# A change to a kernel

A Trainium2 kernel in raw Bass. Each change is traced through the code before it is run; then its result is given, and at the end why.

## The inputs

From the reference program:

~~~python
D_MODEL = 1024
BATCH = 1
SEQ = 256
DEPTH = 4
N_MIXERS = 3
BLOCK = 128
N_BUCKETS = 32
MAX_DISTANCE = 128
N_BIAS_CH = 16
DA_HEADS = 8
DA_QK_DIM = 64
DA_V_DIM = 2 * DA_QK_DIM
SB_HEADS = 16
SB_DIM = D_MODEL // SB_HEADS
SW_Q_HEADS = 16
SW_KV_HEADS = 4
SW_DIM = 64
SW_WINDOW = 128
D_FF = 2752
CONV_W = 3
EPS = 1e-6
NEG = -1e30
N_A = (DEPTH + 2) // 3
N_B = (DEPTH + 1) // 3
N_C = DEPTH // 3
DEPTH_2 = 1
PLE_DIM = 256
D_POOL = 512
POOL_WINDOWS = (2, 4, 8, 16)
N_POOL_GROUPS = len(POOL_WINDOWS)
POOL_GROUP = D_POOL // N_POOL_GROUPS
D_ATTN = D_MODEL - D_POOL
N_HEADS = 8
HEAD_DIM = D_ATTN // N_HEADS
MOBA_BLOCK = 256
MOBA_TOPK = 3
Q_CHUNK = 32
NUM_BUCKETS = 32
D_FF_2 = 2816
CONV_WIDTH = 3
D_IN = D_POOL + 3 * D_ATTN
_drawn_inputs = setup_inputs
def setup_inputs(seed=0):
    out = dict(first_inputs(seed))
    for name, value in second_inputs(seed + 1).items():
        if name != "x":
            out[name + "_2"] = value
    return out
def setup_inputs(seed=0):
    import zlib
    import numpy as np
    out = dict(_drawn_inputs(seed))
    spreads = {}
    factors = {'sw_sinks': 4.085, 'conv_b_2': 5.066}
    for name, (base, spread) in spreads.items():
        noise = np.random.default_rng([zlib.crc32(name.encode()), seed]).standard_normal(out[name].shape)
        drawn = base * np.exp(spread * noise) if base else spread * noise
        out[name] = __import__('jax').numpy.asarray(drawn.astype(out[name].dtype))
    for name, factor in factors.items():
        out[name] = (out[name] * factor).astype(out[name].dtype)
    return out
~~~

## The kernel

This version passes the check below. Parts that the changes do not touch are left out, as marked.

~~~python
from contextlib import ExitStack
import numpy as np
import concourse.bass as bass
import concourse.mybir as mybir
from concourse.alu_op_type import AluOpType as ALU
F32 = mybir.dt.float32
F32R = mybir.dt.float32r
ACT = mybir.ActivationFunctionType
P = 128
S = 256
QB = 128
D = 1024
DT = D // P
FT = 22
RING = 3
STD = DT * 2 * P
DOWN = FT * P
GATE = STD + 2 * 2 * P
NEG = -1e30
EPS = 1e-6
CAUSAL = QB + S
# ... lines 22 to 32 left out
SIZES = []
# ... lines 34 to 49 left out
def build(nc, xT, w_std, w_down, w_gate, params, consts, lam, onehot, tables, pT, out):
    ctx = ExitStack()
    with ctx:
        def sb(name, shape, dt=F32):
            return ctx.enter_context(nc.sbuf_tensor(name, shape, dt))
        def sem(name):
            return ctx.enter_context(nc.semaphore(name))
        w_raw = sb("w_raw", [P, RING, DOWN])
        w_hi = sb("w_hi", [P, RING, DOWN], F32R)
        w_lo = sb("w_lo", [P, RING, DOWN], F32R)
        x = sb("x", [P, DT, S])
        h_hi = sb("h_hi", [P, DT, S], F32R)
        h_lo = sb("h_lo", [P, DT, S], F32R)
        act_both = sb("act_both", [P, FT, 2, S], F32R)
        act_hi, act_lo = act_both[:, :, 0, :], act_both[:, :, 1, :]
        act_pad = act_both[HALF:P, FT - 1, :, :].rearrange("p a b -> p (a b)")
        par = sb("par", [P, NPAR])
        cst = sb("cst", [P, 4 * P])
        ident, ones = cst[:, 0:P], cst[:, P:2 * P]
        neg_tri, neg_ones = cst[:, 2 * P:3 * P], cst[:, 3 * P:4 * P]
        proj = sb("proj", [P, 5, S])
        vtok = sb("vtok", [P, 2, S])
        tmp = sb("tmp", [P, 12, S])
        sq = sb("sq", [P, 2, 2 * S])
        acc = sb("acc", [P, 2 * S])
# ... lines 75 to 80 stand in the diff
        probT = tmp[:, 6:12, :].rearrange("p a b -> p (a b)").rearrange("p (h m c) -> p h m c", h=2, m=2)
        hf = tmp[:, 4:12, :]
        cgate, cval = tmp[:, 0:3, :], tmp[:, 3:6, :]
        banks = [ctx.enter_context(nc.psum_tensor(f"bank{b}", [P, 2 * S], F32)) for b in range(8)]
# ... lines 85 to 88 left out
        ov = banks[7]
# ... lines 90 to 96 left out
        setup_in = sem("setup_in")
# ... lines 98 to 104 left out
        chain_a = sem("chain_a")
        sq_ready = sem("sq_ready")
        acc_done = sem("acc_done")
# ... lines 108 to 113 stand in the diff
        raw_used = sem("raw_used")
        first_scaled = sem("first_scaled")
        hf_done = sem("hf_done")
# ... lines 117 to 129 left out
        dve_step = sem("dve_step")
# ... lines 131 to 161 left out
        stored = sem("stored")
        vec_dram = nc.dram_tensor("vec_dram", (3, 16, NVEC), F32, kind="Internal")
        def param(name, k=0, width=1):
# ... lines 165 to 180 stand in the diff
            return sum(raw_engine(a, t) == e for a in range(1, app + 1) for t in range(DT if a < app else k + 1))
        first_chunk = [c0 for kind, c0, _ in STAGES if kind in ("da", "sb", "sw", "mix", "up")]
        def slot_of(c0, k):
            return (c0 + k) % RING
        SUMS = {}
# ... lines 186 to 192 stand in the diff
            return name[0:4] == "down"
        def sum_part(name, j):
            if is_single(name):
                return (j, j + 1), (0, S), j % 2
            if j < 3:
                return (2 * j, 2 * j + 2), (0, 2 * S), j % 2
            return (j + 3, j + 4), ((j - 3) * S, (j - 2) * S), 1
        block = ctx.enter_context(nc.Block())
        @block.sync
        def _(sp):
# ... lines 203 to 206 left out
            source = {STD: w_std, DOWN: w_down, GATE: w_gate}
            seen = {STD: 0, DOWN: 0, GATE: 0}
            def load(c, slot, width, row, wait=True):
                if wait:
                    sp.wait_ge(lo_ready, c - RING + 1)
                sp.dma_start(w_raw[:, slot, 0:width], source[width][row]).then_inc(arrived[slot], 16)
            c = 0
            while c < CHUNKS:
                width = SIZES[c]
                n = 1
                while c + n < CHUNKS and SIZES[c + n] == width:
                    n += 1
                row = seen[width]
                k = 0
                if c == 0:
                    for k in range(RING):
                        load(k, k, width, k, wait=False)
                        if k == 0:
                            sp.dma_start(par[:, :], params).then_inc(setup_in, 16)
# ... lines 226 to 232 left out
                while k < n:
                    load(c + k, slot_of(c, k), width, row + k)
                    k += 1
                seen[width] += n
# ... lines 237 to 242 left out
        def _(act):
            def split_hi(c, slot, width, turn):
                act.wait_ge(arrived[slot], turn * 16 + 16)
                act.copy(w_hi[:, slot, 0:width], w_raw[:, slot, 0:width]).then_inc(hi_ready, 1)
# ... lines 247 to 261 left out
            def squares(name, j, source=None):
                (a, b), (to, end), n = sum_part(name, j)
                busy = max(j - 1, 0) if is_single(name) else (0, 0, 1, 3, 0)[j]
                if busy:
# ... lines 266 to 271 stand in the diff
                chained[0] += 1
                ins.then_inc(chain_a, 1)
                act.wait_ge(chain_a, chained[0])
            def rms(norm):
# ... lines 276 to 281 stand in the diff
                    if app and k < DT - 1:
                        act.wait_ge(raw_used, raw_count(app, k) - (app - 1))
                    elif app:
                        act.wait_ge(used, first_chunk[app] + 1)
                    act.copy(h_hi[:, k, :], hf[:, k, :]).then_inc(h_hi_done, 1)
            def raw_high(app, k):
                act.mul(h_hi[:, k, :], x[:, k, :], gain_of(app, k)).then_inc(raw_hi, 1)
# ... lines 289 to 291 left out
            def exps(s_half, slot, sink):
                act.wait_ge(nmax_ready, s_half + 1)
                if sink:
                    act.wait_ge(sink_shift, sink)
                    act.activation(small[:, slot, 4, :], small[:, slot, 4, :], ACT.Exp)
                for m in range(2):
                    for qb, (a, b) in enumerate(((0, QB), (QB, CAUSAL))):
                        n = 2 * m + qb
                        last = act.activation(prob[:, slot, m, a:b], prob[:, slot, m, a:b], ACT.Exp,
                                              bias=small[:, slot, 1, n:n + 1],
                                              accum_out=small[:, slot, 2, n:n + 1])
                last.then_inc(exp_done, 1)
            def copy_probT(s_half, slot, maps):
                act.wait_ge(trans_done, s_half + 1)
                for m in range(maps):
                    last = act.copy(probT[:, slot, m, :], tp[m][:, 0:CAUSAL])
                last.then_inc(probT_done, 1)
            def mix_high(half, tile):
                act.wait_ge(pv_done, half + 1)
                act.copy(act_hi[:, tile, :], ov[:, 0:S]).then_inc(mix_hi, 1)
            def head_squares(half, d_half, slot):
                act.wait_ge(pv_done, half + 1)
                act.copy(u_sb[:, slot, :], ov[:, 0:S]).then_inc(head_out, 1)
                act.wait_ge(head_out, d_half + 1)
                act.activation(u_sb[:, 2 + slot, :], u_sb[:, slot, :], ACT.Square).then_inc(head_sq, 1)
            def head_rms(d_half, slot):
                act.wait_ge(head_stat, d_half + 1)
                act.activation(u_sb[:, 2 + slot, :], tp[1][:, 0:S], ACT.Ln, bias=odd[:, 7:8],
                               scale=1.0 / P).then_inc(head_rstd, 1)
                act.wait_ge(head_rstd, d_half * 2 + 1)
                act.activation(u_sb[:, 2 + slot, :], u_sb[:, 2 + slot, :], ACT.Exp, scale=-0.5)\
# ... lines 323 to 337 left out
            squares("x", 0)
            squares("x", 1)
            act.wait_ge(x_in[1], 16)
            for j in range(2, 5):
                squares("x", j)
            split_hi(0, 0, SIZES[0], 0)
            postponed = []
            def postponed_splits():
                for c0_, k_ in postponed:
                    next_split(c0_, k_)
                postponed.clear()
            half = s_half = d_half = b_half = ffn = app = 0
            layer = 0
            prev = "x"
# ... lines 352 to 358 stand in the diff
                    if c0 == 0:
                        for c in (1, 2):
# ... lines 361 to 366 stand in the diff
                            if k:
                                act.wait_ge(bank_free, RING + c0 + 1)
                                act.wait_ge(used, c0 + k + 1)
# ... lines 370 to 374 left out
                    if kind in ("da", "mix"):
                        first_tile = 0 if kind == "da" else 4
                        maps = 1 if kind == "da" else 2
                        da = kind == "da"
                        def group(i, more):
# ... lines 380 to 388 left out
                            if not more and not da:
                                act.wait_ge(used, at + 1)
                                for g in range(4):
                                    bank = pj[slot_of(g0, g // 2 * 2)]
                                    act.mul(act_hi[:, g, :], bank[:, g % 2 * S:g % 2 * S + S],
                                            param("pool_scale", g)).then_inc(pool_hi, 1)
# ... lines 395 to 518 left out
                elif kind == "wo":
                    name = f"wo{layer}"
                    last_bank = val_bank[slot_of(c0, 3)]
                    def squared(k):
# ... lines 523 to 533 left out
                        (a, b), _, _ = sum_part(name, k)
                        source = (last_bank[:, 0:S] if k == 4 else
                                  pj[slot_of(c0, k)][:, 0:(b - a) * S])
                        squares(name, k, source)
                        done = act.copy(tmp[:, a:b, :].rearrange("p a b -> p (a b)"), source)
                        if k != 3:
                            done.then_inc(bank_free, 1)
                    def raw(*tiles):
                        if layer < 4:
                            for k in tiles:
                                raw_high(app, k)
# ... lines 545 to 561 left out
                    rms(SUMS[name][2])
                    if layer == 4:
                        for j in range(5):
# ... lines 565 to 571 stand in the diff
                    next_split(c0, 3)
                    split_h(app)
                    app += 1
                elif kind == "up":
                    convs = 2 if ffn < 4 else 1
                    def half_step(j, c, slot):
# ... lines 578 to 580 left out
                        act.activation(cgate[:, slot, :], pj[slot][:, 0:S], ACT.Identity, bias=par[:, at + 3:at + 4],
                                       scale=par[:, at + 2:at + 3]).then_inc(conv_init, 2)
# ... lines 583 to 586 left out
                    def step(j, c, slot, split):
# ... lines 588 to 593 left out
                        for v in range(convs):
# ... lines 595 to 598 left out
                            source = u_sb[:, v, :] if isinstance(j, int) and j == 0 else bank[slot][:, 0:S]
                            if isinstance(j, int) and j == 0:
                                act.wait_ge(first_scaled, first_scaled_count(ffn, v))
                            act.activation(to[:, slot, :], source, ACT.Identity,
                                           bias=col(3), scale=col(2)).then_inc(conv_init, 1)
# ... lines 604 to 618 left out
                elif kind == "down":
                    load_tables(EXP_AND_LN)
                    name = f"down{layer}"
                    for k in range(DT):
# ... lines 623 to 646 stand in the diff
                        for k in range(DT):
                            act.wait_ge(hf_done, app * DT + k + 1)
                            act.copy(h_hi[:, k, :], x[:, k, :]).then_inc(h_hi_done, 1)
                        next_split(c0, DT - 1)
                    else:
                        prev = name
                        postponed.append((c0, DT - 1))
                    layer += 1
                else:
                    for k in range(n):
                        act.wait_ge(used, c0 + k + 1)
                        act.activation(tmp[:, 2 * k:2 * k + 2, :].rearrange("p a b -> p (a b)"),
# ... lines 659 to 661 left out
        def _(dve):
            steps = [0]
            def wait_step():
                dve.wait_ge(dve_step, steps[0])
            def split_lo(c, slot, width):
                dve.wait_ge(hi_ready, c + 1)
                dve.tensor_tensor(w_lo[:, slot, 0:width], w_raw[:, slot, 0:width],
                                  w_hi[:, slot, 0:width].bitcast(F32), ALU.subtract).then_inc(lo_ready, 1)
# ... lines 670 to 681 left out
                split_lo(n if i is None else i * RING + n, n % RING, SIZES[n])
            def add_squares(name, j):
# ... lines 684 to 690 stand in the diff
                    terms = [(total, sq[:, n, 0:S]), (total, sq[:, n, S:2 * S])]
                    before = max(2 * j - 1, 0)
                    if j == 0:
                        terms = [(sq[:, n, 0:S], sq[:, n, S:2 * S])]
                for k, (a, b) in enumerate(terms):
                    if SUMS[name][0] + before + k:
                        dve.wait_ge(acc_done, SUMS[name][0] + before + k)
                    if j == 0 and is_single(name):
                        dve.tensor_copy(total, b).then_inc(acc_done, 1)
                    else:
                        dve.tensor_tensor(total, a, b, ALU.add).then_inc(acc_done, 1)
            def normalise(app, norm):
                dve.wait_ge(rstd_done, norm + 1)
# ... lines 704 to 707 left out
                for k in range(DT):
                    dve.scalar_tensor_tensor(hf[:, k, :], x[:, k, :], gain_of(app, k), rstd[:, :],
                                             ALU.mult, ALU.mult).then_inc(hf_done, 1)
# ... lines 711 to 713 left out
            def raw_low(app, k):
                dve.wait_ge(raw_hi, raw_count(app, k))
                dve.scalar_tensor_tensor(h_lo[:, k, :], x[:, k, :], gain_of(app, k), h_hi[:, k, :].bitcast(F32),
                                         ALU.mult, ALU.subtract).then_inc(raw_lo[1], 1)
            def scaled_first(c, to, factors):
                dve.wait_ge(used, c + 1)
                for t, factor in enumerate(factors):
                    last = dve.scalar_tensor_tensor(to[:, t, :], pj[c % RING][:, t * S:t * S + S], factor,
                                                    rstd[:, :], ALU.mult, ALU.mult)
                last.then_inc(bank_free, 1)
            def take_scores(half, s_half, turn, slot, sink):
# ... lines 725 to 727 left out
                for m in range(2):
                    table = (act_hi, act_lo)[m]
                    for qb, (a, b, keys) in enumerate(((0, QB, QB), (QB, CAUSAL, S))):
                        n = 2 * m + qb
                        bias = table[:, 8 + slot, keys - 1::-1].bitcast(F32)
                        last = dve.tensor_tensor_reduce(prob[:, slot, m, a:b], sc[m][:, a:b],
                                                        bias, 1.0, NEG * 10,
                                                        ALU.add, ALU.max, small[:, slot, 0, n:n + 1])
                last.then_inc(scores_taken, 1)
# ... lines 737 to 740 left out
                else:
                    col = param("sinks", 4 * sink, 4)
                    dve.tensor_tensor(small[:, slot, 0, :], small[:, slot, 0, :], col, ALU.max)\
                       .then_inc(dve_step, 1)
# ... lines 745 to 750 left out
            def divide(s_half, slot, sink, base, lam_col=None):
                dve.wait_ge(exp_done, s_half + 1)
                done = 0
                def step(ins):
                    nonlocal done
                    done += 1
                    ins.then_inc(dve_step, 1)
                    dve.wait_ge(dve_step, base + done)
# ... lines 759 to 762 left out
                if lam_col is None:
                    for m in range(2):
                        for qb, (a, b) in enumerate(spans):
                            n = 2 * m + qb
                            last = dve.tensor_scalar(prob[:, slot, m, a:b], prob[:, slot, m, a:b],
                                                     small[:, slot, 3, n:n + 1], None, ALU.mult)
                else:
# ... lines 770 to 774 left out
                    for qb, (a, b) in enumerate(spans):
                        last = dve.scalar_tensor_tensor(prob[:, slot, 0, a:b], prob[:, slot, 0, a:b],
                                                        small[:, slot, 3, qb:qb + 1], prob[:, slot, 1, a:b],
                                                        ALU.mult, ALU.add)
                last.then_inc(probs_done, 1)
                return done
            def add_normed(gain, signal, after=None):
                def scaled(k):
                    dve.scalar_tensor_tensor(tmp[:, k, :], tmp[:, k, :], param(gain, k),
                                             rstd[:, :], ALU.mult, ALU.mult).then_inc(dve_step, 1)
                    steps[0] += 1
                scaled(0)
                for k in range(DT):
                    if k + 1 < DT:
                        scaled(k + 1)
                    dve.wait_ge(dve_step, steps[0] - (1 if k + 1 < DT else 0))
                    dve.tensor_tensor(x[:, k, :], x[:, k, :], tmp[:, k, :], ALU.add).then_inc(signal, 1)
                    if after is not None:
                        after(k)
            def mix_low(half, tile):
                dve.wait_ge(mix_hi, half + 1)
                dve.tensor_tensor(act_lo[:, tile, :], ov[:, 0:S], act_hi[:, tile, :].bitcast(F32),
                                  ALU.subtract).then_inc(mix_lo, 1)
            def head_normed(d_half, slot, da_layer):
                dve.wait_ge(head_rstd, d_half * 2 + 2)
                dve.scalar_tensor_tensor(u_sb[:, slot, :], u_sb[:, slot, :], odd[:, 4 + da_layer:5 + da_layer],
                                         u_sb[:, 2 + slot, :], ALU.mult, ALU.mult).then_inc(head_norm, 1)
            def head_low(half, slot, tile):
                dve.wait_ge(mix_hi, half + 1)
                dve.tensor_tensor(act_lo[:, tile, :], u_sb[:, slot, :], act_hi[:, tile, :].bitcast(F32),
                                  ALU.subtract).then_inc(mix_lo, 1)
# ... lines 806 to 811 stand in the diff
            for j in range(3):
                add_squares("x", j)
            split_lo(0, 0, SIZES[0])
            def first_layer():
# ... lines 816 to 819 left out
                for l in range(2):
                    for a in range(2):
                        dve.tensor_tensor_reduce(tmp[:, 0, 64 * (2 * l + a):64 * (2 * l + a) + 64],
                                                 lam_sb[:, l, 128 * a:128 * a + 64],
                                                 lam_sb[:, l, 128 * a + 64:128 * a + 128], 1.0, 0.0,
                                                 ALU.mult, ALU.add, odd[:, 2 * l + a:2 * l + a + 1])\
                           .then_inc(lam_dots, 1)
                for t in range(3):
                    dve.wait_ge(vec_psum, t + 1)
                    dve.tensor_copy((sq[0:16, 0, 0:NVEC], sq[0:16, 1, 0:NVEC], acc[0:16, 0:NVEC])[t],
                                    banks[3 + t][0:16, 0:NVEC]).then_inc(vec_sb, 1)
                dve.wait_ge(lam_exp, 1)
                for l in range(2):
                    dve.tensor_tensor(odd[:, 2 * l:2 * l + 1], odd[:, 2 * l + 1:2 * l + 2], odd[:, 2 * l:2 * l + 1],
                                      ALU.subtract).then_inc(dve_step, 1)
                    dve.tensor_scalar(odd[:, 4 + l:5 + l], param("subln", l), 1.0 - lambda_init(3 * l), None,
                                      ALU.mult).then_inc(dve_step, 1)
                    steps[0] += 2
                wait_step()
                for l in range(2):
# ... lines 840 to 845 stand in the diff
                for c0_, k_ in postponed:
                    next_split(c0_, k_)
                postponed.clear()
            def sum_behind(name, k):
                for t in (k - 1, k) if k == DT - 1 else (k - 1,):
                    if t >= 0 and raw_engine(app, t):
                        raw_low(app, t)
                if k % 2 and k > 1:
                    add_squares(name, k // 2 - 1)
# ... lines 855 to 857 left out
            prev = "x"
            for kind, c0, n in STAGES:
                if kind in ("da", "sb", "sw", "mix"):
                    groups = 2 if kind == "mix" else 4
                    if c0 == 0:
                        dve.wait_ge(setup_in, 16)
                    normalise(app, SUMS[prev][2])
# ... lines 865 to 870 left out
                    app += 1
                    lead = 0
                    if kind == "mix":
# ... lines 874 to 879 stand in the diff
                        lam_col = odd[:, 2 * da_layer:2 * da_layer + 1] if kind == "da" else None
                        base = steps[0]
                        first_tile = 0 if kind == "da" else 4
                        da = kind == "da"
                        def group(i, more):
# ... lines 885 to 895 left out
                            if not more and not da:
                                dve.wait_ge(pool_hi, 4)
                                for g in range(4):
                                    bank = pj[slot_of(g0, g // 2 * 2)]
                                    last = dve.scalar_tensor_tensor(act_lo[:, g, :], bank[:, g % 2 * S:g % 2 * S + S],
                                                                    param("pool_scale", g),
                                                                    act_hi[:, g, :].bitcast(F32),
                                                                    ALU.mult, ALU.subtract)
                                last.then_inc(bank_free, 1)
# ... lines 905 to 914 left out
                                head_low(q + 1, 1, t + 1)
                            else:
# ... lines 917 to 922 stand in the diff
                            with dve.Fori(0, groups - 1) as i:
                                group(i, True)
# ... lines 925 to 927 left out
                        steps[0] += 2 * per * groups
# ... lines 929 to 933 left out
                    elif kind == "sb":
# ... lines 935 to 980 left out
                elif kind == "wo":
# ... lines 982 to 1011 left out
                    else:
                        dve.wait_ge(rstd_done, SUMS[name][2] + 1)
# ... lines 1014 to 1021 left out
                elif kind == "up":
                    def half_step(j, c, slot):
                        at = j * 8 + PARAM["conv"] + ffn * FT * 8
                        dve.wait_ge(conv_init, (j + ffn * FT) * 2 + 2)
                        dve.scalar_tensor_tensor(cgate[:, slot, 1:S], pj[slot][:, 0:S - 1], par[:, at + 1:at + 2],
                                                 cgate[:, slot, 1:S], ALU.mult, ALU.add).then_inc(conv_part, 3)
                        dve.wait_ge(conv_part, (j + ffn * FT) * 3 + 3)
                        dve.scalar_tensor_tensor(cgate[:, slot, 2:S], pj[slot][:, 0:S - 2], par[:, at:at + 1],
                                                 cgate[:, slot, 2:S], ALU.mult, ALU.add).then_inc(bank_free, 1)
                        next_split(c, 0)
                        dve.wait_ge(gated, j + ffn * FT + 1)
                        dve.tensor_tensor(cval[0:HALF, slot, :], cgate[0:HALF, slot, :], cval[0:HALF, slot, :],
                                          ALU.mult).then_inc(prod_done, 1)
                    def step(j, c, slot, split):
# ... lines 1036 to 1044 left out
                        if first:
                            dve.wait_ge(used, c + 1)
                            for v, bank in enumerate((pj, val_bank)):
                                dve.tensor_tensor(u_sb[:, v, :], bank[slot][:, 0:S], rstd[:, :],
                                                  ALU.mult).then_inc(first_scaled, 1)
                        def source(v):
# ... lines 1051 to 1067 left out
                        if convs == 2:
                            dve.wait_ge(bank_free, c + (RING + 1))
                            dve.tensor_tensor(cval[:, slot, :], cgate[:, slot, :], cval[:, slot, :],
                                              ALU.mult).then_inc(prod_done, 1)
                        else:
                            dve.tensor_tensor(cval[:, slot, :], source(1), cgate[:, slot, :],
                                              ALU.mult).then_inc(bank_free, 1)
# ... lines 1075 to 1083 left out
                elif kind == "down":
                    name = f"down{layer}"
                    for k in range(DT):
                        if layer < 4:
                            dve.wait_ge(used, c0 + k + 1)
                            dve.tensor_tensor(x[:, k, :], pj[slot_of(c0, k)][:, 0:S], x[:, k, :], ALU.add)\
                               .then_inc(x_main, 1)
                            dve.wait_ge(x_main, layer * DT + k + 1)
                            dve.tensor_tensor(x[:, k, :], pj[slot_of(c0, k)][:, S:2 * S], x[:, k, :], ALU.add)\
# ... lines 1093 to 1111 stand in the diff
                        dve.wait_ge(rstd_done, SUMS[name][2] + 1)
                        def low(k):
                            if k % 2:
# ... lines 1115 to 1120 left out
                    else:
                        prev = name
                        postponed.append((c0, DT - 1))
                    layer += 1
                else:
                    for k in range(n):
                        next_split(c0, k)
                        both = tmp[:, 2 * k:2 * k + 2, :].rearrange("p a b -> p (a b)")
                        xk = x[:, 2 * k:2 * k + 2, :].rearrange("p a b -> p (a b)")
                        dve.wait_ge(sig_done, k + 1)
                        dve.tensor_tensor(both, val_bank[k % 3][:, :], both, ALU.mult).then_inc(bank_free, 1)
# ... lines 1132 to 1259 left out
        def _(pe):
# ... lines 1261 to 1267 left out
            def wide_product(bank, weights, moving, start, stop):
                for k, ((wh, wl), (xh, pair)) in enumerate(zip(weights, moving)):
                    pe.matmul(bank[:, 0:S], wl, xh, start=start and k == 0, stop=False, skip_group_check=True)
                    done = pe.matmul(bank[:, :], wh, pair, start=False, stop=stop and k == len(weights) - 1,
# ... lines 1272 to 1284 left out
            def first_outputs(app, sums, shared=True, raw=None):
                for k in range(DT):
# ... lines 1287 to 1298 left out
                    else:
                        pe.wait_ge(raw_lo[raw_engine(app, k)], raw_lo_count(app, k))
                    for n, (dst, operands) in enumerate(sums):
                        (wh, wl), (xh, xl), swap = operands(k)
                        a, b = (xl, wh) if swap else (wh, xl)
                        done = pe.matmul(dst, a, b, start=False, stop=k == DT - 1, skip_group_check=shared)
                    if raw is not None and k < DT - 1:
                        done.then_inc(raw_used, 1)
# ... lines 1307 to 1320 left out
            def project_half(c, slot, tile):
                if tile == 0:
                    chunk_ready(c)
                done = outputs(slot, tile, pj[slot][:, tile * S:tile * S + S])
                if tile:
                    done.then_inc(used, 1)
            def out_part(c, slot, tile, a, b, dst=None, start=None):
# ... lines 1328 to 1331 left out
                done = product(pj[slot][:, tile * S:tile * S + S] if dst is None else dst,
# ... lines 1333 to 1335 left out
                if tile and b == DT:
                    done.then_inc(used, 1)
                return done
            def project_tokens(slot, at, a, width, blocks=(0, 1)):
                for b in blocks:
                    done = product(pj[slot][:, at + b * width:at + (b + 1) * width],
                                   [h_tile(k, b * P, b * P + P) for k in range(DT)],
                                   [(w_hi[:, slot, k * S + a:k * S + a + width],
                                     w_lo[:, slot, k * S + a:k * S + a + width]) for k in range(DT)])
                if blocks[-1] == 1:
                    done.then_inc(used, 1)
            def project_v(c, slot):
                chunk_ready(c)
# ... lines 1349 to 1361 stand in the diff
                    pe.wait_ge(scores_taken, s_half)
                for m in range(2):
                    q = proj[64 * m:64 * m + 64, q_tile, :]
# ... lines 1365 to 1367 left out
                    done = pe.matmul(sc[m][:, QB:CAUSAL], q[:, QB:S], k, start=True, stop=True)
                done.then_inc(scores_done, 1)
            def transposes(s_half, slot, maps):
                pe.wait_ge(probs_done, s_half + 1)
                for m in range(maps):
                    for b in range(3):
                        done = pe.transpose(tp[m][:, b * P:b * P + P], prob[:, slot, m, b * P:b * P + P], ident)
                done.then_inc(trans_done, 1)
            def heads(half, slot, columns):
# ... lines 1377 to 1379 left out
                for m, a in enumerate(columns):
                    to = ov[n * m:n * m + n, :]
                    pe.matmul(to[:, 0:S], vtok[:, 0, a:a + n], probT[:, slot, m, 0:S], start=True, stop=False)
                    done = pe.matmul(to[:, QB:S], vtok[:, 1, a:a + n], probT[:, slot, m, S:CAUSAL],
                                     start=False, stop=True)
                done.then_inc(pv_done, 1)
# ... lines 1386 to 1395 left out
            for kind, c0, n in STAGES:
                if kind in ("da", "mix"):
# ... lines 1398 to 1420 left out
                    def beside(i, more, k, part):
# ... lines 1422 to 1433 left out
                        elif k == 0:
# ... lines 1435 to 1440 left out
                            for g in (2 * part, 2 * part + 1):
                                done = product(bank[:, g % 2 * S:g % 2 * S + S], [w_tile(slot, g, P, 0)],
                                               [(act_hi[:, 16 + g, :], act_lo[:, 16 + g, :])])
                            if part:
                                done.then_inc(used, 1)
# ... lines 1446 to 1498 left out
                elif kind == "sb":
                    def sb_scores(b, slot):
# ... lines 1501 to 1508 left out
                        done.then_inc(scores_done, 1)
                    def cumulate(b, slot):
# ... lines 1511 to 1520 left out
                        done.then_inc(cum_done, 1)
# ... lines 1522 to 1598 left out
                elif kind == "wo":
# ... lines 1600 to 1617 left out
                    for t, dst in enumerate((pj[slot][:, 0:S], val_bank[slot][:, 0:S])):
# ... lines 1619 to 1621 left out
                        done = out_part(c0 + 3, slot, t, DT // 2, DT, dst)
                        if t == 0:
                            done.then_inc(tile6_done, 1)
                    prev = f"wo{layer}"
                    if layer == 4:
                        statistic(prev)
                        prev = "res_a"
# ... lines 1629 to 1649 left out
                elif kind == "down":
                    def down(c, slot, a=0, b=FT):
# ... lines 1652 to 1654 left out
                        if layer < 4:
                            hidden = [(act_hi[:, k, :], act_both[:, k, :, :].rearrange("p a b -> p (a b)"))
                                      for k in range(a, b)]
                            done = wide_product(pj[slot], weights, hidden, a == 0, b == FT)
                        else:
                            hidden = [(act_hi[:, k, :], act_lo[:, k, :]) for k in range(a, b)]
                            done = product(pj[slot][:, 0:S], weights, hidden, start=a == 0, stop=b == FT)
                        if b == FT:
                            done.then_inc(used, 1)
# ... lines 1664 to 1670 left out
                    for k in range(2):
                        down(c0 + k, slot_of(c0, k), early, FT)
                    with pe.Fori(0, 2) as i:
# ... lines 1674 to 1682 stand in the diff
                    def embedding(k):
                        slot = slot_of(c0, k)
                        chunk_ready(c0 + k)
# ... lines 1686 to 1747 left out
    for layer in range(4):
# ... lines 1749 to 1773 left out
    for layer in range(4):
# ... lines 1775 to 1780 left out
    for name, source in (("mix_pre", "g_mix_pre_2"), ("mix_post", "g_mix_post_2"),
                         ("ffn_pre", "g_ffn_pre_2"), ("ffn_post", "g_ffn_post_2")):
# ... lines 1783 to 1818 left out
~~~

## The check

Each version is built for the chip and then run in the instruction-level simulator with its race detector on. The run must end, and the outputs must be finite and agree with the reference within bounds. A version can fail by a data race, a semaphore race, a deadlock, NaN or inf, wrong values, a read of memory that it has not written, or a refusal by the build. The simulator fills memory that was never written with NaN and refuses most reads of bytes that still belong to an earlier tile. The race detector takes semaphore waits and drains, with what follows from them, as order. Queue order serves between TensorE's matmuls and transposes, except in the row-tile case below; on another engine it does not order a compute instruction's write after an earlier compute instruction's read, whatever the distance. It also counts as data races, when nothing orders them, two engines on one PSUM bank and 32-partition quadrant, reads included; two matmuls from different row tiles of one tiling mode into one bank and quadrant; and two Pool instructions in which different Q7 cores both read or both write the same 16 partitions, the cores being counted from each operand's start partition. A wait on an engine's compute instruction covers its earlier compute instructions. Most reads of SBUF or PSUM bytes last written under another tensor's name are refused, padding included.

## Change 1, to the kernel above

~~~diff
--- before.py
+++ after.py
@@ -75,6 +75,8 @@
         rstd = sb("rstd", [P, S])
         small = sb("small", [P, 2, 5, 4])
         odd = sb("odd", [P, 8])
+        both_gains = sb("both_gains", [P, DT])
+        root_gain = sb("root_gain", [P, DT])
         wait_mark = sb("wait_mark", [P, 2])
         u_sb = sb("u_sb", [P, 4, S])
         prob = tmp[:, 0:6, :].rearrange("p a b -> p (a b)").rearrange("p (h m c) -> p h m c", h=2, m=2)
@@ -108,6 +110,8 @@
         x_ready = sem("x_ready")
         stat_done = sem("stat_done")
         rstd_done = sem("rstd_done")
+        final_rstd = sem("final_rstd")
+        x_final = sem("x_final")
         raw_hi = sem("raw_hi")
         raw_lo = [sem(f"raw_lo{e}") for e in range(2)]
         xg_done = sem("xg_done")
@@ -165,16 +169,18 @@
             at = PARAM[name] + k
             return par[:, bass.ds(at, width)] if not isinstance(at, int) else par[:, at:at + width]
         def gain_of(app, k):
-            if app >= 8:
-                return param(("mix_pre", "ffn_pre")[app - 8], k)
+            if app == 8:
+                return both_gains[:, k:k + 1]
+            if app > 8:
+                return param("ffn_pre", k)
             return param(("attn_norm", "ffn_norm")[app % 2], app // 2 * DT + k)
         def first_scaled_count(ffn, v):
             return 2 * ffn + v + 1
         def raw_count(app, k):
             return (app - 1) * DT + k + 1
         def raw_engine(app, k):
-            if app >= 8:
-                return int(k not in ((1, 4), (1, 3, 5))[app - 8])
+            if app > 8:
+                return int(k not in (1, 3, 5))
             return int(k >= 6 or (app % 2 and k % 2))
         def raw_lo_count(app, k):
             e = raw_engine(app, k)
@@ -186,7 +192,7 @@
         added = parts = 0
         for name, singles in ([("x", False)]
                               + [(f"{k}{l}", k == "down") for l in range(4) for k in ("wo", "down")]
-                              + [("final", False), ("wo4", False), ("res_a", False), ("down4", True)]):
+                              + [("wo4", False), ("res_a", False), ("down4", True)]):
             SUMS[name] = (added, parts, len(SUMS))
             added, parts = added + (7 if singles else 5), parts + (8 if singles else 5)
         def is_single(name):
@@ -266,6 +272,8 @@
                     act.wait_ge(acc_done, SUMS[name][0] + busy)
                 if source is None:
                     source = x[:, a:b, :].rearrange("p a b -> p (a b)")
+                if name == "down3":
+                    act.activation(sq[:, n, S:2 * S], source, ACT.Square, scale=root_gain[:, a:a + 1])
                 act.activation(sq[:, n, to:end], source, ACT.Square).then_inc(sq_ready, 1)
             chained = [0]
             def chain(ins):
@@ -276,6 +284,12 @@
                 act.wait_ge(stat_done, norm + 1)
                 chain(act.activation(rstd[:, :], ov[:, 0:S], ACT.Ln, bias=odd[:, 7:8], scale=1.0 / D))
                 act.activation(rstd[:, :], rstd[:, :], ACT.Exp, scale=-0.5).then_inc(rstd_done, 1)
+            def both_rms(norm):
+                act.wait_ge(stat_done, norm + 1)
+                chain(act.activation(rstd[:, :], ov[:, S:2 * S], ACT.Ln, bias=odd[:, 6:7], scale=1.0 / D))
+                act.activation(rstd[:, :], rstd[:, :], ACT.Exp, scale=-0.5).then_inc(rstd_done, 1)
+                chain(act.activation(tmp[:, 0, :], ov[:, 0:S], ACT.Ln, bias=odd[:, 7:8], scale=1.0 / D))
+                act.activation(tmp[:, 0, :], tmp[:, 0, :], ACT.Exp, scale=-0.5).then_inc(final_rstd, 1)
             def split_h(app):
                 for k in range(DT):
                     act.wait_ge(hf_done, app * DT + k + 1)
@@ -352,7 +366,7 @@
             for kind, c0, n in STAGES:
                 if kind in ("da", "sb", "sw", "mix"):
                     groups = 2 if kind == "mix" else 4
-                    rms(SUMS[prev][2])
+                    (both_rms if prev == "down3" else rms)(SUMS[prev][2])
                     postponed_splits()
                     split_h(app)
                     app += 1
@@ -361,6 +375,10 @@
                             split_hi(c, c, SIZES[c], 0)
                         act.wait_ge(lam_dots, 4)
                         act.activation(odd[:, 0:4], odd[:, 0:4], ACT.Exp).then_inc(lam_exp, 1)
+                        act.wait_ge(setup_in, 16)
+                        chain(act.activation(root_gain[:, :], param("final_norm", 0, DT), ACT.Square))
+                        chain(act.activation(root_gain[:, :], root_gain[:, :], ACT.Ln, bias=odd[:, 7:8]))
+                        chain(act.activation(root_gain[:, :], root_gain[:, :], ACT.Exp, scale=0.5))
                     lead = 0
                     if kind == "mix":
                         for k in range(2):
@@ -565,7 +583,7 @@
                             if j == 2:
                                 next_split(c0, 2)
                             for k in range(*sum_part("res_a", j)[0]):
-                                act.wait_ge(x_ready, DT + k + 1)
+                                act.wait_ge(x_ready, k + 1)
                                 raw_high(app, k)
                             squares("res_a", j)
                         rms(SUMS["res_a"][2])
@@ -623,24 +641,14 @@
                         if layer < 4:
                             act.wait_ge(bank_free, RING + c0 + k + 1)
                             squares(name, k)
-                            if layer < 3:
-                                raw_high(app, k)
+                            raw_high(app, k)
                         else:
                             act.wait_ge(used, c0 + k + 1)
                             squares(name, k, pj[slot_of(c0, k)][:, 0:S])
                             act.copy(tmp[:, k, :], pj[slot_of(c0, k)][:, 0:S]).then_inc(bank_free, 1)
                         if k < DT - 1:
                             next_split(c0, k)
-                    if layer == 3:
-                        rms(SUMS[name][2])
-                        postponed.append((c0, DT - 1))
-                        for j in range(5):
-                            for k in range(*sum_part("final", j)[0]):
-                                act.wait_ge(x_ready, k + 1)
-                                raw_high(app, k)
-                            squares("final", j)
-                        prev = "final"
-                    elif layer == 4:
+                    if layer == 4:
                         act.wait_ge(p_in, 16)
                         act.copy(act_hi[:, 0:2, :], u_sb[:, 0:2, :]).then_inc(p_hi, 1)
                         rms(SUMS[name][2])
@@ -684,7 +692,11 @@
                 n = sum_part(name, j)[2]
                 total = acc[:, 0:S]
                 dve.wait_ge(sq_ready, SUMS[name][1] + j + 1)
-                if is_single(name):
+                if name == "down3":
+                    total = acc[:, :]
+                    terms = [(total, sq[:, n, :])]
+                    before = j
+                elif is_single(name):
                     terms = [(total, sq[:, n, 0:S])]
                     before = j
                 else:
@@ -806,6 +818,8 @@
             for b, free in enumerate([bank_free] * RING + [act_free] * RING):
                 dve.memset(small[:, b // 5, b % 5, :], 0.0).then_inc(free, 1)
             dve.memset(act_pad.bitcast(F32), 0.0).then_inc(pad_zero, 1)
+            dve.memset(odd[:, 6:7], EPS * EPS).then_inc(dve_step, 1)
+            steps[0] += 1
             dve.memset(odd[:, 7:8], EPS).then_inc(dve_step, 1)
             steps[0] += 1
             wait_step()
@@ -840,6 +854,9 @@
                     dve.tensor_scalar(odd[:, 2 * l:2 * l + 1], odd[:, 2 * l:2 * l + 1], -lambda_init(3 * l), None,
                                       ALU.add).then_inc(dve_step, 1)
                     steps[0] += 1
+                dve.tensor_tensor(both_gains[:, :], param("final_norm", 0, DT), param("mix_pre", 0, DT), ALU.mult)\
+                   .then_inc(dve_step, 1)
+                steps[0] += 1
                 wait_step()
             postponed = []
             def postponed_splits():
@@ -874,6 +891,11 @@
                         for k in range(2):
                             next_split(c0, k)
                         lead = 2
+                        dve.wait_ge(final_rstd, 1)
+                        for k in range(DT):
+                            last = dve.scalar_tensor_tensor(x[:, k, :], x[:, k, :], param("final_norm", k),
+                                                            tmp[:, 0, :], ALU.mult, ALU.mult)
+                        last.then_inc(x_final, 1)
                     g0 = c0 + lead
                     if kind in ("da", "mix"):
                         per = 3 if kind == "da" else 1
@@ -917,6 +939,8 @@
                                 mix_low(q + 1, t + 1)
                         next_split(g0, 0)
                         next_split(g0, 1)
+                        if not da:
+                            dve.wait_ge(x_final, 1)
                         take_scores(half, s_half, s_half // 2, 0, None)
                         assert divide(s_half, 0, False, base, lam_col) == per
                         if groups > 2:
@@ -1093,19 +1117,11 @@
                                .then_inc(bank_free, 1)
                         if k < DT - 1:
                             add_squares(name, k)
-                        if layer < 3 and raw_engine(app, k):
+                        if layer < 4 and raw_engine(app, k):
                             raw_low(app, k)
                         if k < DT - 1:
                             next_split(c0, k)
-                    if layer == 3:
-                        dve.wait_ge(rstd_done, SUMS[name][2] + 1)
-                        for k in range(DT):
-                            dve.scalar_tensor_tensor(x[:, k, :], x[:, k, :], param("final_norm", k),
-                                                     rstd[:, :], ALU.mult, ALU.mult).then_inc(x_ready, 1)
-                            sum_behind("final", k)
-                        postponed.append((c0, DT - 1))
-                        prev = "final"
-                    elif layer == 4:
+                    if layer == 4:
                         dve.wait_ge(p_hi, 1)
                         dve.tensor_tensor(act_lo[:, 0:2, :], u_sb[:, 0:2, :], act_hi[:, 0:2, :].bitcast(F32),
                                           ALU.subtract).then_inc(p_lo, 1)
@@ -1349,13 +1365,14 @@
                 project_tokens(slot, 0, 0, 2 * P)
             def statistic(name):
                 singles = is_single(name)
+                width = 2 * S if name == "down3" else S
                 added, parts, _ = SUMS[name]
                 pe.wait_ge(acc_done, added + (7 if singles else 5))
-                pe.matmul(ov[:, 0:S], ones, acc[:, 0:S], start=True, stop=False)
+                pe.matmul(ov[:, 0:width], ones, acc[:, 0:width], start=True, stop=False)
                 for j in ((7,) if singles else (3, 4)):
                     _, (a, b), n = sum_part(name, j)
                     pe.wait_ge(sq_ready, parts + j + 1)
-                    done = pe.matmul(ov[:, 0:S], ones, sq[:, n, a:b], start=False, stop=j in (7, 4))
+                    done = pe.matmul(ov[:, 0:width], ones, sq[:, n, a:a + width], start=False, stop=j in (7, 4))
                 done.then_inc(stat_done, 1)
             def scores(s_half, q_tile, k_tile):
                 if not isinstance(s_half, int) or s_half:
@@ -1674,9 +1691,8 @@
                         for k in range(RING):
                             down(i * RING + (c0 + 2 + k), slot_of(c0, 2 + k))
                     prev = f"down{layer}"
-                    if layer >= 3:
+                    if layer == 4:
                         statistic(prev)
-                        prev = "final"
                     ffn += 1
                     layer += 1
                 else:
~~~

### Trace

1. The hunks in order.
- New SBUF `both_gains` and `root_gain`, [128, 8] each.
- New semaphores `final_rstd`, `x_final`.
- `gain_of(8, k)` becomes `both_gains`; `raw_engine(8, k)` takes the generic rule.
- `SUMS` loses "final".
- `squares` writes a second Square to `sq[:, n, S:2S]` for down3.
- `both_rms` reads both halves of `ov` and writes `rstd` and `tmp[:, 0]`.
- ACT's mix stage calls `both_rms`; its first layer forms `root_gain`.
- The `res_a` wait on `x_ready` drops by DT.
- ACT's down3 joins the ordinary path, with `raw_high`.
- `add_squares` adds 512 columns for down3.
- DVE sets `odd[:, 6]`, forms `both_gains`, rescales `x` in the mix stage, and waits `x_final` before the first scores.
- DVE's down3 block goes; `raw_low` covers layer 3.
- PE `statistic` widens to 2*S for down3 and is called at the end of down only for layer 4.

2. Algebra. Let m be the mean of x², g the final gain and M the mean of g²x². The old path gives x·g/sqrt(m+e), then a second norm. The product is x·g·gpre/sqrt(M + e·m + e²). Does the code supply e·m? `root_gain` is exp(0.5·ln(g²+EPS)), so its square is g²+EPS. The weighted sum divided by D is M + e·m, and `odd[:, 6:7]` holds EPS*EPS. The final scale for `x` uses `ov[:, 0:S]` with bias EPS. Both formulas match, and a negative g is harmless because `both_gains` keeps its sign.

3. First writes of the new names. `both_gains` is written by DVE in `first_layer` with `dve_step` and `wait_step()`; its first read is in down3, after ACT has waited on much later DVE signals such as `bank_free`. `root_gain` is written by three ACT instructions, each in `chain`, after `act.wait_ge(setup_in, 16)`, the value DVE also uses. `odd[:, 6:7]` is set before DVE's initial `wait_step()`. No printed line uses column 6 otherwise (0:4, 4:6 and 7 are the others). The memset raises `steps[0]` too, and `base = steps[0]` follows it.

4. `sq` during down3. For j=0, slot 0 and for j=1, slot 1 are written without a wait on `acc_done`. Could wo3's statistic still read slot 1, columns S:2S? It signals `stat_done`, and ACT passed `rms(SUMS["wo3"][2])` first. For j=2, busy=1 waits for addition 0; for j=7, busy=6 waits for addition 5, the previous user of slot 1. The weighted Square comes before the plain one that increments `sq_ready`, so the wait covers both.

5. `acc` during down3. At j=0 `tensor_copy(acc[:, :], sq[:, 0, :])` initialises all 512 columns, so the upper half does not need an earlier value. At j=1 the wait is SUMS+1, at j=6 it is SUMS+6, giving 7 increments. `statistic` waits added+7 and takes j=7 from `sq[:, 1, 0:512]`. The bank holds 512 fp32, so the output fits and `start=True` covers the full width. The earlier upper-half use `acc[0:16, 0:NVEC]` is from the first layer; its DMA also reads columns that later layers overwrite, so the old ordering serves.

6. Norm numbering. Old order was down3, final, wo4; new order is down3, wo4. PE used to do down3's statistic at once and then call it for "final" from the mix stage. Now `prev = "down3"` goes there. ACT and DVE leave `prev = name` through their else branch, so all three use one norm index. Each norm still yields one `stat_done` and one `rstd_done`.

7. `x_ready`. The old block gave 8 increments and `res_a` waited for 8+k+1; the block is gone and the wait is k+1. The first remaining increment is for tile 0, so the count agrees. Any left-out waiter on `x_ready` cannot be checked.

8. Raw products for app 8. In down3 ACT does `raw_high(8, k)` after `bank_free` for tile k. DVE does `raw_low` for k=6, 7; k=0 to 5 belong to engine 0, whose code is left out. `raw_count(8, k)` is 57+k, as before. `raw_lo_count` takes its counts from `raw_engine`, so both sides shift together if the hidden loop calls it. `h_hi` is free because ACT's `bank_free` wait leads through DVE's `used` wait to PE being past the up matmuls.

9. `both_rms`: `rstd_done` fires before `ov[:, 0:S]` is read. Could PE overwrite bank 7 meanwhile? PE's next printed `ov` writer is `heads`, whose probabilities need `probT`, copied by ACT after `both_rms`. DVE's `normalise` touches no `ov`. The bank conflict closes there. The write to `tmp[:, 0]` lands on old `cgate` slot 0, last used in up; down's PE work already waited for its products. `hf` is `tmp[:, 4:12]`, disjoint.

10. In-place rescale of `x`. DVE read `x` in `normalise` for `hf`, and queue order does not cover a write after that read. ACT's `split_h` waits `hf_done` for each tile and then signals `h_hi_done`. The DVE tail of `normalise` is left out; `h_lo` must be taken from `hf` and the new `h_hi`, which needs `h_hi_done`, so that wait would close the hazard for the tiles whose `h_hi_done` it waits for; `next_split(c0, 0)` closes it for all eight, since ACT signals its `hi_ready` after `split_h`. Readers on engine 0 are covered along the same path: PE waits `raw_lo`, signals `raw_used`, and ACT waits for it before `h_hi_done`. ACT's reads of `x` precede `final_rstd`, which DVE waits for directly.

11. `tmp[:, 0]` against `prob`. `take_scores` writes `prob`, which overlays `tmp[:, 0:6]`, on the same DVE that read `tmp[:, 0]`. `dve.wait_ge(x_final, 1)` stands before the first call, and the last of eight instructions signals. That wait also covers the new `x` for the later `add_normed`. Does anything in the mix stage write `tmp[:, 0]` between `both_rms` and the rescale? The `scaled_first` destination and the lead-chunk copies are in left-out lines, so this is not shown.

12. Deadlock. DVE waits `final_rstd` after the lead splits; ACT signals it before `split_h`, with only `stat_done` ahead. `statistic("down3")` needs seven additions and `sq_ready` 8, all done in the down stage without waiting for the mix stage. The last split stays postponed on both engines, as in layers 0 to 2. No cycle appears.

13. Space and operands. The growth is 64 bytes per partition and two semaphores; the SBUF total cannot be formed without `NPAR`. The [P, 1] scale and bias are forms the Trainium skill's ScalarE page allows. The Squares write SBUF at fp32.

14. Weighing. Counts, formula and orders agree in the printed code. The riskiest new access is the in-place write of `x` with `tmp[:, 0]` as factor; `final_rstd`, the path through ACT's `hf_done` waits and the `x_final` wait close it, short of an unseen use of `tmp[:, 0]`. The forecast is a pass, with a data race as the main remaining risk.

Verdict before the run: it passes the check (chance of passing: 73 in 100).

### Result

The version passed the check. It also gave the right result on a Trainium2 chip.

## Why change 1 passed

A near version failed with a data race:

~~~text
RaceCondition: Single-core race (core 0)
WRITE(tmp) without proper synchronization with prior op READ(tmp) which is DVE instruction #1407, but this WRITE is only synchronized with DVE instructions through #1399.
Prior Instruction I-5204 : DVE TensorScalarPtr out=[dt.float32@x_set+1792:[[2048, 128], [1, 256]]] in=[dt.float32@x_set+1792:[[2048, 128], [1, 256]], dt.float32@par_set+71:[[998, 128], [1, 1]], dt.float32@tmp_set:[[3072, 128], [1, 256]]] op0=AluOpType.mult reverse0=False op1=AluOpType.mult reverse1=False apply_transpose=False is_tensor_scalar_addr=False is_scalar_tensor_tensor=True is_tensor_tensor_scan=False negate_second_output=False 
[cut]
~~~

From that version to this one:

~~~diff
--- before.py
+++ after.py
@@ -112,4 +112,5 @@
         rstd_done = sem("rstd_done")
         final_rstd = sem("final_rstd")
+        x_final = sem("x_final")
         raw_hi = sem("raw_hi")
         raw_lo = [sem(f"raw_lo{e}") for e in range(2)]
@@ -893,6 +894,7 @@
                         dve.wait_ge(final_rstd, 1)
                         for k in range(DT):
-                            dve.scalar_tensor_tensor(x[:, k, :], x[:, k, :], param("final_norm", k), tmp[:, 0, :],
-                                                     ALU.mult, ALU.mult)
+                            last = dve.scalar_tensor_tensor(x[:, k, :], x[:, k, :], param("final_norm", k),
+                                                            tmp[:, 0, :], ALU.mult, ALU.mult)
+                        last.then_inc(x_final, 1)
                     g0 = c0 + lead
                     if kind in ("da", "mix"):
@@ -938,4 +940,6 @@
                         next_split(g0, 0)
                         next_split(g0, 1)
+                        if not da:
+                            dve.wait_ge(x_final, 1)
                         take_scores(half, s_half, s_half // 2, 0, None)
                         assert divide(s_half, 0, False, base, lam_col) == per
~~~

The easiest place to break is the new use of `tmp[:, 0, :]`. In the mix stage DVE reads it as the factor of eight in-place rescales of `x`. `take_scores` then writes `prob`, which is laid over `tmp[:, 0:6, :]`, from the same DVE queue. The check's rule decides the case: on an engine other than TensorE, queue order does not order a compute instruction's write after an earlier compute instruction's read, whatever the distance. This version puts `last.then_inc(x_final, 1)` on the eighth rescale and `dve.wait_ge(x_final, 1)` before the first `take_scores`. A wait on an engine's compute instruction covers its earlier compute instructions, so one increment serves all eight reads.

The near version lacks the semaphore, the increment and the wait. Its message names the read I-5204: x offset 1792 = 7 * 256, so k = 7, with `tmp` at offset 0 as the last input. That read is DVE #1407, while the write is ordered only through #1399. The gap is 8 instructions, the length of the rescale loop. The part of the message printed above does not name the writer; it is likely the first `tensor_tensor_reduce` into `prob[:, slot, m, a:b]`, the next printed DVE write over `tmp`. Before the change the mix stage had no such read of `tmp[:, 0, :]`. The near version on a chip: not run.

The trace in hindsight. Step 11 decided it: it names the overlay of `prob` on `tmp[:, 0:6]`, the DVE reads before it, and the `x_final` wait in front of the first `take_scores`. The recount agrees: `raw_count(8, k)` = 57+k, growth 2 * 8 * 4 = 64 bytes, seven additions for down3.

Left-out lines carried part of steps 6 and 7, the tail of `normalise` and the engine 0 products in steps 8 and 10, the `probT` wait of `heads` in step 9, and the lead-chunk writes in step 11. Step 5's remark on the DMA was a guess. The pass settles these doubts for the check: no race, deadlock or wrong value arose from them.

To carry over. When a change has a compute instruction read a scratch tile that a later compute instruction's write reaches under another name on the same non-TensorE engine, check that a wait that covers the last read, or an explicit drain, stands before that write, because the check does not take queue order for it.
